# Rework of the Newton refinement in the triangular inverse, and of the partition placement of Z, E and the scan operands for the backward direction

A Trainium2 kernel in Tile, reviewed for correctness before it was run.

## The reference

~~~python
import jax
import jax.numpy as jnp
from jax import lax
import numpy as np
D_MODEL = 2048
BATCH = 1
SEQ = 256
DEPTH = 1
GRID_W = 64
CTX_LEN = 256
HEAD_DIM = 64
D_RWKV = D_MODEL // 2
N_RWKV_HEADS = D_RWKV // HEAD_DIM
D_CONV = D_MODEL // 4
D_FOURIER = D_MODEL // 4
N_FOURIER_GROUPS = D_FOURIER // HEAD_DIM
D_MIX = D_RWKV + D_CONV + D_FOURIER
DECAY_LORA = 96
ICLR_LORA = 96
GATE_LORA = 256
D_FF = ((8 * D_MODEL + 3 * 256 - 1) // (3 * 256)) * 256
N_MOD = 6
RMS_EPS = 1e-6
GN_EPS = 64e-5
KK_EPS = 1e-12
R0 = 0
K0 = R0 + D_RWKV
V0 = K0 + D_RWKV
WD0 = V0 + D_RWKV
AD0 = WD0 + DECAY_LORA
GD0 = AD0 + ICLR_LORA
RW_COLS = GD0 + GATE_LORA
CG0 = RW_COLS
CX0 = CG0 + D_CONV
CB0 = CX0 + D_CONV
FT0 = CB0 + D_CONV
D_IN = FT0 + D_FOURIER
kernel_name = "hybrid_rwkv7_shortconv_fnet_dit"
def rms_norm(x, g):
    xf = x.astype(jnp.float32)
    y = xf * lax.rsqrt(jnp.mean(xf * xf, axis=-1, keepdims=True) + RMS_EPS)
    return (y * g.astype(jnp.float32)).astype(x.dtype)
def adaln(cvec, w, b):
    m = jax.nn.silu(cvec) @ w + b
    return jnp.split(m[:, None, :], N_MOD, axis=-1)
def modulate(h, shift, scale):
    return h * (1.0 + scale) + shift
def conv3(u, w):
    pad = [(0, 0)] * (u.ndim - 2) + [(1, 1), (0, 0)]
    up = jnp.pad(u, pad)
    return up[..., :-2, :] * w[0] + up[..., 1:-1, :] * w[1] + up[..., 2:, :] * w[2]
def grid_conv3(u, w):
    b, l, ch = u.shape
    rows = l // GRID_W
    return conv3(u.reshape(b, rows, GRID_W, ch), w).reshape(b, l, ch)
def rwkv_streams(rw, dec_w0, dec_up, iclr_a0, iclr_up, k_k, k_a):
    rw = rw.astype(jnp.float32)
    b, l = rw.shape[:2]
    def heads(t):
        return t.reshape(b, l, N_RWKV_HEADS, HEAD_DIM)
    r = rw[..., R0:K0]
    k = rw[..., K0:V0]
    v = rw[..., V0:WD0]
    wd = jnp.tanh(rw[..., WD0:AD0])
    ad = rw[..., AD0:GD0]
    gd = rw[..., GD0:RW_COLS]
    kk = heads(k * k_k)
    kk = kk / jnp.maximum(jnp.sqrt(jnp.sum(kk * kk, axis=-1, keepdims=True)), KK_EPS)
    per_dir = []
    for d in range(2):
        w_log = -jax.nn.softplus(-(dec_w0[d] + wd @ dec_up[d])) - 0.5
        a = jax.nn.sigmoid(iclr_a0[d] + ad @ iclr_up[d])
        kd = k * (1.0 + (a - 1.0) * k_a)
        per_dir.append((heads(jnp.exp(-jnp.exp(w_log))), heads(kd), heads(a)))
    return heads(r), heads(v), kk, per_dir, gd
def wkv_scan(r, w, k, v, kk, a, s0, reverse):
    def step(s, inp):
        r_t, w_t, k_t, v_t, kk_t, a_t = inp
        sa = jnp.einsum('bhij,bhj->bhi', s, -kk_t)
        s = (s * w_t[:, :, None, :] + sa[..., None] * (kk_t * a_t)[:, :, None, :]
             + v_t[..., None] * k_t[:, :, None, :])
        return s, jnp.einsum('bhij,bhj->bhi', s, r_t)
    xs = tuple(jnp.moveaxis(t, 1, 0) for t in (r, w, k, v, kk, a))
    s_fin, ys = lax.scan(step, s0, xs, reverse=reverse)
    return jnp.moveaxis(ys, 0, 1), s_fin
def rwkv_mix(streams, s0, ln_w, ln_b, r_k, g_up):
    r, v, kk, per_dir, gd = streams
    (wf, kf, af), (wb, kb, ab) = per_dir
    yf, sf = wkv_scan(r, wf, kf, v, kk, af, s0[0], False)
    yb, sb = wkv_scan(r, wb, kb, v, kk, ab, s0[1], True)
    y = yf + yb
    mu = jnp.mean(y, axis=-1, keepdims=True)
    var = jnp.mean(jnp.square(y - mu), axis=-1, keepdims=True)
    y = ((y - mu) * lax.rsqrt(var + GN_EPS) * ln_w.reshape(N_RWKV_HEADS, HEAD_DIM)
         + ln_b.reshape(N_RWKV_HEADS, HEAD_DIM))
    y = y + jnp.sum(r * (kf + kb) * r_k, axis=-1, keepdims=True) * v
    b, l = y.shape[:2]
    g = jax.nn.sigmoid(gd) @ g_up
    return y.reshape(b, l, D_RWKV) * g, (sf, sb)
def short_conv_mix(p, conv_w, conv_fn):
    return p[..., CB0:FT0] * conv_fn(p[..., CG0:CX0] * p[..., CX0:CB0], conv_w)
def fourier_mix(p):
    u = p[..., FT0:D_IN].astype(jnp.float32)
    b, l = u.shape[:2]
    u = u.reshape(b, l, N_FOURIER_GROUPS, HEAD_DIM)
    y = jnp.fft.fftn(u, axes=(1, 3), norm='ortho').real
    return y.reshape(b, l, D_FOURIER).astype(p.dtype)
def ffn(h, wg, wu, wd):
    return (jax.nn.silu(h @ wg) * (h @ wu)) @ wd
def setup_inputs(seed: int = 0) -> dict:
    key = jax.random.key(seed)
    ks = jax.random.split(key, 32)
    f32 = jnp.float32
    def nrm(k, shape, s):
        return jax.random.normal(k, shape, f32) * s
    L = DEPTH
    left = jax.random.uniform(ks[8], (L, 1, RW_COLS), f32, 0.0, 0.4)
    right = jax.random.uniform(ks[9], (L, 1, RW_COLS), f32, 0.0, 0.4)
    rw_shift = jnp.concatenate([left, 1.0 - 0.5 * (left + right), right], axis=1)
    return {
        'x': nrm(ks[0], (BATCH, SEQ, D_MODEL), 1.0),
        'c': nrm(ks[1], (BATCH, D_MODEL), 1.0),
        'ctx': nrm(ks[2], (BATCH, CTX_LEN, D_MODEL), 1.0),
        'c_ctx': nrm(ks[3], (D_MODEL,), 1.0),
        'w_mod': nrm(ks[4], (L, D_MODEL, N_MOD * D_MODEL), 0.5 * D_MODEL ** -0.5),
        'b_mod': nrm(ks[5], (L, N_MOD * D_MODEL), 0.02),
        'norm_mix': 1.0 + nrm(ks[6], (L, D_MODEL), 0.05),
        'w_in': nrm(ks[7], (L, D_MODEL, D_IN), D_MODEL ** -0.5),
        'rw_shift': rw_shift,
        'dec_w0': jax.random.uniform(ks[10], (L, 2, D_RWKV), f32, -6.0, 1.0),
        'dec_up': nrm(ks[11], (L, 2, DECAY_LORA, D_RWKV), 0.5 * DECAY_LORA ** -0.5),
        'iclr_a0': nrm(ks[12], (L, 2, D_RWKV), 0.1),
        'iclr_up': nrm(ks[13], (L, 2, ICLR_LORA, D_RWKV), 0.5 * ICLR_LORA ** -0.5),
        'k_k': 0.85 + nrm(ks[14], (L, D_RWKV), 0.05),
        'k_a': 1.0 + nrm(ks[15], (L, D_RWKV), 0.05),
        'r_k': nrm(ks[16], (L, N_RWKV_HEADS, HEAD_DIM), 0.1),
        'ln_w': 1.0 + nrm(ks[17], (L, D_RWKV), 0.05),
        'ln_b': nrm(ks[18], (L, D_RWKV), 0.02),
        'g_up': nrm(ks[19], (L, GATE_LORA, D_RWKV), GATE_LORA ** -0.5),
        'conv_w': nrm(ks[20], (L, 3, D_CONV), 0.5),
        'w_out': nrm(ks[21], (L, D_MIX, D_MODEL), D_MIX ** -0.5),
        'norm_ffn': 1.0 + nrm(ks[22], (L, D_MODEL), 0.05),
        'w_gate': nrm(ks[23], (L, D_MODEL, D_FF), D_MODEL ** -0.5),
        'w_up': nrm(ks[24], (L, D_MODEL, D_FF), D_MODEL ** -0.5),
        'w_down': nrm(ks[25], (L, D_FF, D_MODEL), D_FF ** -0.5),
        'norm_final': 1.0 + nrm(ks[26], (D_MODEL,), 0.05),
    }
def reference(x, c, ctx, c_ctx, w_mod, b_mod, norm_mix, w_in, rw_shift, dec_w0, dec_up,
              iclr_a0, iclr_up, k_k, k_a, r_k, ln_w, ln_b, g_up, conv_w, w_out,
              norm_ffn, w_gate, w_up, w_down, norm_final):
    xc = ctx
    s_zero = jnp.zeros((ctx.shape[0], N_RWKV_HEADS, HEAD_DIM, HEAD_DIM), jnp.float32)
    for i in range(DEPTH):
        sh1, sc1, ga1, sh2, sc2, ga2 = adaln(c, w_mod[i], b_mod[i])
        csh1, csc1, cga1, csh2, csc2, cga2 = adaln(c_ctx[None, :], w_mod[i], b_mod[i])
        px = modulate(rms_norm(x, norm_mix[i]), sh1, sc1) @ w_in[i]
        pc = modulate(rms_norm(xc, norm_mix[i]), csh1, csc1) @ w_in[i]
        rw_args = (dec_w0[i], dec_up[i], iclr_a0[i], iclr_up[i], k_k[i], k_a[i])
        out_args = (ln_w[i], ln_b[i], r_k[i], g_up[i])
        yc_rw, s_ctx = rwkv_mix(rwkv_streams(conv3(pc[..., :RW_COLS], rw_shift[i]), *rw_args),
                                (s_zero, s_zero), *out_args)
        yx_rw, _ = rwkv_mix(rwkv_streams(conv3(px[..., :RW_COLS], rw_shift[i]), *rw_args),
                            s_ctx, *out_args)
        yx = jnp.concatenate([yx_rw.astype(px.dtype),
                              short_conv_mix(px, conv_w[i], grid_conv3),
                              fourier_mix(px)], axis=-1) @ w_out[i]
        x = x + ga1 * yx
        x = x + ga2 * ffn(modulate(rms_norm(x, norm_ffn[i]), sh2, sc2),
                          w_gate[i], w_up[i], w_down[i])
        if i < DEPTH - 1:
            yc = jnp.concatenate([yc_rw.astype(pc.dtype),
                                  short_conv_mix(pc, conv_w[i], conv3),
                                  fourier_mix(pc)], axis=-1) @ w_out[i]
            xc = xc + cga1 * yc
            xc = xc + cga2 * ffn(modulate(rms_norm(xc, norm_ffn[i]), csh2, csc2),
                                 w_gate[i], w_up[i], w_down[i])
    return rms_norm(x, norm_final)
_drawn_inputs = setup_inputs
def setup_inputs(seed=0):
    import zlib
    import numpy as np
    out = dict(_drawn_inputs(seed))
    spreads = {}
    factors = {'norm_mix': 2.807,
     'dec_up': 8.0,
     'iclr_a0': 8.0,
     'k_k': 135.279,
     'k_a': 4.868,
     'ln_w': 52.359,
     'ln_b': 193.051,
     'norm_ffn': 3.758,
     'c_ctx': 3.702}
    for name, (base, spread) in spreads.items():
        noise = np.random.default_rng([zlib.crc32(name.encode()), seed]).standard_normal(out[name].shape)
        drawn = base * np.exp(spread * noise) if base else spread * noise
        out[name] = jnp.asarray(drawn.astype(out[name].dtype))
    for name, factor in factors.items():
        out[name] = (out[name] * factor).astype(out[name].dtype)
    return out
~~~

## The kernel before

This version passed the check below.

Parts that the change does not touch are left out, as marked.

~~~python
from contextlib import ExitStack
import numpy as np
import concourse.bacc as bacc
import concourse.bass as bass
import concourse.tile as tile
from concourse import mybir
from concourse.bass_utils import run_bass_kernel_spmd
F32 = mybir.dt.float32
F32R = mybir.dt.float32r
F16 = mybir.dt.float16
AF = mybir.ActivationFunctionType
ALU = mybir.AluOpType
PSUM = bass.MemoryType.PSUM
P = 128
D = 2048
KT = D // P
L = 256
NP = 8
C = 64
NC = L // C
FF = 5632
NFF = FF // P
EC = float(np.exp(-0.5))
RMS_EPS = 1e-6
GN_EPS = 64e-5
KK_EPS = 1e-12
HN = slice(96, 112)
HV = (slice(0, 64), slice(64, 128))
WD0, AD0, GD0, CG0, CX0, CB0, FT0 = 3072, 3168, 3264, 3520, 4032, 4544, 5056
NA = 5
WA_COLS = 192 + NA * P
WM_CH = 512
G4 = 4
NV = 3
GM = 4
LOG = 1
WMB = 4
SMB = 2
WSB = 3
FILL = 0.65
ROUND_C = 2.2
ROUND_L = 2.1
IDLE = 2
ROUND_T = 2.0
GNW = 4
PERIOD = 15
MVR = 0.9
HOLD = 8
# ... lines 49 to 58 left out
VC = Cols()
# ... lines 60 to 64 left out
CC = Cols()
for _n, _w in (("ident", P), ("selc", 2), ("bmean", P), ("i64", C), ("strict", 2 * C), ("incl", 2 * C), ("scanm", L + 1),
               ("sel", NP * 16), ("me", 1), ("mo", 1), ("meh", 1), ("moh", 1),
               ("mehn", 1), ("mohn", 1), ("one", 2)):
    CC.add(_n, _w)
DC = Cols()
for _n, _w in (("cd", P), ("sd", P), ("cl", 2 * L), ("sl", 2 * L)):
    DC.add(_n, _w)
def make_consts():
# ... lines 74 to 82 left out
    two = lambda m: np.concatenate([m, m], 0)
    put("i64", two(np.eye(C)))
    sm = np.zeros((P, 2, 6, C), np.float32)
    for l in range(6):
# ... lines 87 to 98 left out
    put("scanm", np.tile((np.arange(L + 1) % C != 0)[None], (P, 1)).astype(np.float32))
# ... lines 100 to 126 left out
def pack_inputs(inp):
# ... lines 128 to 131 left out
    o["xin"] = xc.reshape(2 * L, KT, P).transpose(2, 1, 0)
    o["cc"] = np.stack([fm(g["c_ctx"]), fm(g["c"][0])], 2)
    wm = g["w_mod"][0].reshape(KT, P, 6, KT, P)
    o["wma"] = wm[:, :, 0:2].transpose(3, 1, 0, 2, 4).reshape(KT, P, KT, 2 * P)
# ... lines 136 to 151 left out
    v = np.zeros((P, VC.n), np.float32)
    def put(name, a, rows=P):
        s, e = VC.at[name]
        v[:rows, s:e] = a.reshape(rows, e - s)
    put("b_mod", g["b_mod"][0].reshape(6 * KT, P).T)
    for n in ("norm_mix", "norm_ffn"):
# ... lines 158 to 173 left out
class Builder:
# ... lines 175 to 179 left out
    def t(self, pool, shape, dt, tag, bufs=None):
        self.uid += 1
        kw = {} if bufs is None else {"bufs": bufs}
        return pool.tile(list(shape), dt, tag=tag, name=f"{tag}_{self.uid}", **kw)
    def wide(self, dt):
        return self.t(self.cp, [P, KT, L + 2], dt, "XH0")
    def dump(self, name, ap):
        if name in self.dbg:
            self.nc.sync.dma_start(self.dbg[name], ap)
    def vec(self, name, i=None, n=1, rows=P):
        s, e = VC.at[name]
        if i is None:
            return self.vecs[:rows, s:e]
        return self.vecs[:rows, s + i:s + i + n]
    def cst(self, name, i=0, n=None, rows=slice(0, P)):
        s, e = CC.at[name]
        return self.consts[rows, s + i:(e if n is None else s + i + n)]
    def mm(self, out, lhsT, rhs, start, stop):
        self.last = self.nc.tensor.matmul(out, lhsT=lhsT, rhs=rhs, start=start, stop=stop)
# ... lines 199 to 220 left out
    def split(self, hi, lo, src, he, le):
        if he is self.nc.scalar:
            he.copy(hi, src)
        else:
            he.tensor_copy(hi, src)
        le.tensor_tensor(lo, src, hi.bitcast(F32), op=ALU.subtract)
    def wblock(self, src, n, g, pool, tag="w32", bufs=None):
        w = self.t(pool, [P, g, P], F32, tag, bufs)
# ... lines 229 to 234 left out
    def headsel(self, p, slot):
        t = self.adT[HN, P * slot:P * slot + P]
        self.nc.gpsimd.tensor_copy(t.rearrange("k (h i) -> k h i", h=2),
                                   self.cst("ident", 96 + 2 * p, 2, HN).unsqueeze(2).to_broadcast([16, 2, C]))
        return t
    def rsqrt(self, out, v, tmp):
# ... lines 241 to 250 left out
    def rms_finish(self, sums, pool, pspool, n, tag, scaled=False):
# ... lines 252 to 262 left out
        for j in range(4):
            self.mm(p3[:, j * m:j * m + m], self.cst("ident", 32 * j, 1).to_broadcast([P, P]), r, True, True)
        return p3
    def conv3(self, out, ps, taps, groups, glen):
# ... lines 267 to 274 left out
    def build(self, stop_after=None):
        tc, nc, a = self.tc, self.nc, self.a
        with ExitStack() as base:
            cp = base.enter_context(tc.tile_pool(name="cp", bufs=1))
            self.cp = cp
            self.cct = self.t(cp, [P, KT, 2], F32, "cct")
            self.vecs = self.t(cp, [P, VC.n], F32, "vecs")
            self.consts = self.t(cp, [P, CC.n], F32, "consts")
            nc.sync.dma_start(self.cct, a["cc"])
            self.XH = [self.wide(F32R)[:, :, :L], self.t(cp, [P, KT, L], F32R, "XH1")]
            self.XL = [self.t(cp, [P, KT, L], F32R, f"XL{s}") for s in range(2)]
            self.mod = self.t(cp, [P, 4, KT], F32, "mod")
            self.ones32 = self.t(cp, [P, 32], F32, "ones32")
            nc.gpsimd.memset(self.ones32, 1.0)
            with ExitStack() as kvs:
                kv = kvs.enter_context(tc.tile_pool(name="kv", bufs=1, side="right"))
# ... lines 291 to 300 left out
                if True:
                    with ExitStack() as pa:
                        self.phase_a(pa)
                    if stop_after == "A":
                        return
                    self.wst = kvs.enter_context(tc.tile_pool(name="wst", bufs=WSB, reuse_waits="tile"))
                    self.mp = kvs.enter_context(tc.tile_pool(name="mp", bufs=1, reuse_waits="tile"))
                    self.pj = kvs.enter_context(tc.tile_pool(name="pj", bufs=2, space=PSUM, reuse_waits="tile"))
                    self.pp = kvs.enter_context(tc.tile_pool(name="pp", bufs=2, space=PSUM, reuse_waits="tile"))
                    self.iv = kvs.enter_context(tc.tile_pool(name="iv", bufs=1, space=PSUM, reuse_waits="tile"))
                    self.ps = kvs.enter_context(tc.tile_pool(name="pst", bufs=1, space=PSUM, reuse_waits="tile"))
                    self.phase_kv()
                    if stop_after == "Mk":
                        return
                    with tc.manual_schedule(engines={mybir.EngineType.PE}):
                        self.recurrence()
                if stop_after == "M":
                    return
            with ExitStack() as pf:
                self.phase_ffn(pf)
    def small_prep(self, pa):
        nc, cp = self.nc, self.cp
        self.hw0 = self.t(cp, [P, 16], F32, "hw0")
        self.ha0 = self.t(cp, [P, 16], F32, "ha0")
        nc.vector.tensor_scalar_mul(self.hw0, self.vec("dec_w0"), 0.5)
        nc.vector.tensor_scalar_mul(self.ha0, self.vec("iclr_a0"), 0.5)
        ka = self.vec("k_a")
        self.ab = self.t(cp, [P, 4, NP], F32, "ab")
        c = self.cst
        ts = nc.vector.tensor_scalar
        ts(self.ab[:, 0], ka, c("moh"), c("meh"), op0=ALU.mult, op1=ALU.add)
        ts(self.ab[:, 1], ka, c("mohn"), c("mo"), op0=ALU.mult, op1=ALU.add)
        nc.vector.tensor_scalar_add(self.ab[:, 1], self.ab[:, 1], c("meh"))
        ts(self.ab[:, 2], ka, c("meh"), c("moh"), op0=ALU.mult, op1=ALU.add)
        ts(self.ab[:, 3], ka, c("mehn"), c("me"), op0=ALU.mult, op1=ALU.add)
        nc.vector.tensor_scalar_add(self.ab[:, 3], self.ab[:, 3], c("moh"))
        self.kab = self.t(cp, [P, 2, NP], F32, "kab")
        nc.vector.tensor_scalar_mul(self.kab[:, 0], ka, 0.5)
        ts(self.kab[:, 1], ka, -1.0, 2.0, op0=ALU.mult, op1=ALU.add)
        self.i16 = self.t(cp, [P, C], F16, "i16")
        nc.vector.tensor_copy(self.i16, self.cst("i64"))
        self.m16 = self.t(cp, [P, 14, C], F16, "m16")
        for h in range(2):
            m32 = self.t(pa, [P, 7 * C], F32, "wa")
            nc.sync.dma_start(m32, self.a["masks"][:, 7 * C * h:7 * C * h + 7 * C])
            nc.gpsimd.tensor_copy(self.m16[:, 7 * h:7 * h + 7].rearrange("p a b -> p (a b)"), m32)
    def phase_a(self, st):
        tc, nc, a = self.tc, self.nc, self.a
        pa = st.enter_context(tc.tile_pool(name="pa", bufs=2))
        ps = st.enter_context(tc.tile_pool(name="psA", bufs=1, space=PSUM))
        x32 = [self.t(pa, [P, 2 * L], F32, f"x32_{k}", 1) for k in range(KT)]
        for k in range(KT):
            nc.sync.dma_start(x32[k], a["xin"][:, k])
        n0 = P + 2
        nc.sync.dma_start(self.consts[:, :n0], a["consts"][:, :n0])
        nc.sync.dma_start(self.vecs, a["vecs"])
        sc = self.sc = self.t(self.cp, [P, KT, 32], F32, "sc")
        th = self.t(pa, [P, KT, 2], F32, "th", 1)
        nc.gpsimd.memset(sc, 0.0)
        nc.scalar.activation(th, self.cct, AF.Tanh, scale=0.5)
        nc.vector.scalar_tensor_tensor(th, th, 1.0, self.cct, op0=ALU.add, op1=ALU.mult)
        nc.vector.tensor_scalar_mul(sc[:, :, 0:2], th, 0.5)
        pst = self.t(ps, [P, 2 * L], F32, "pacc5")
        for k in range(KT):
            sq = self.t(pa, [P, 2 * L], F32, "xn", 3)
            if k % 2:
                nc.scalar.square(sq, x32[k])
            else:
                nc.vector.tensor_tensor(sq, x32[k], x32[k], op=ALU.mult)
            self.rms_add(pst, sq, k)
        prs = self.rms_finish(pst, pa, ps, 2 * L, "pacc6")
        rstd = self.t(pa, [P, 2 * L], F32, "rstd", 1)
        nc.vector.tensor_copy(rstd, prs)
        widths = [96, 96] + [P] * NA
        offs = np.cumsum([0] + widths)
        acc = [self.t(ps, [P, 2 * L], F32, f"pacc{b}") for b in range(2 + NA)]
        bm = self.vec("b_mod").rearrange("p (j k) -> p j k", j=6)
        for k in range(KT):
            am = self.t(pa, [P, 2 * P], F32, "am")
            pmk = self.t(ps, [P, 2 * L], F32, "pmod")
            for h in range(KT // GM):
                wm = self.t(pa, [P, GM, 2 * P], F32, "wm", 24 // GM)
                nc.sync.dma_start(wm, a["wma"][k, :, GM * h:GM * h + GM])
                for j in range(GM):
# ... lines 385 to 387 left out
            if k == 4:
                nc.sync.dma_start(self.consts[:, n0:], a["consts"][:, n0:])
                self.small_prep(pa)
            nc.vector.tensor_copy(am, pmk[:, :2 * P])
            for h in range(2):
                self.mm(pmk[:, 2 * P + 2 * h:2 * P + 2 * h + 2], am[:, P * h:P * h + P], self.cst("selc"), True, True)
            m4 = self.t(pa, [P, 2, 2], F32, "m4")
            nc.vector.tensor_tensor(m4, pmk[:, 2 * P:2 * P + 4].rearrange("p (j s) -> p j s", j=2),
                                    bm[:, 0:2, k].unsqueeze(2).to_broadcast([P, 2, 2]), op=ALU.add)
            nc.vector.tensor_scalar(m4[:, 1], m4[:, 1], 1.0, self.vec("norm_mix", k), op0=ALU.add, op1=ALU.mult)
            xn = self.t(pa, [P, 2 * L], F32, "xn", 3)
            nc.vector.tensor_tensor(xn, x32[k], rstd, op=ALU.mult)
            for s in range(2):
                sl = slice(s * L, s * L + L)
                nc.scalar.activation(xn[:, sl], xn[:, sl], AF.Identity, bias=m4[:, 0, s:s + 1], scale=m4[:, 1, s:s + 1])
                self.split(self.XH[s][:, k], self.XL[s][:, k], xn[:, sl], nc.scalar, nc.vector)
            wa = self.t(pa, [P, WA_COLS], F32, "wa", 2)
            nc.sync.dma_start(wa, a["wia"][k])
            wh = self.t(pa, [P, WA_COLS], F32R, "wh", 2)
            wl = self.t(pa, [P, WA_COLS], F32R, "wl", 2)
            self.split(wh, wl, wa, nc.vector, nc.gpsimd)
            for b in (*range(5, 2 + NA), *range(5)):
# ... lines 410 to 424 left out
    def project(self, blk, streams):
        try:
            g = self.project_steps(blk, streams)
            while True:
                next(g)
        except StopIteration as e:
# ... lines 431 to 439 left out
    def phase_kv(self):
# ... lines 441 to 448 left out
        for p in range(NP):
            sq = self.t(self.mp, [P, 2 * L], F32, "bkt", 4)
            for s, kk in ((0, self.kctx), (1, self.klat)):
                nc.scalar.activation(sq[:, s * L:s * L + L], kk[p] if s == 0 else kk[:, p], AF.Square, scale=self.vec("k_k", p))
            self.mm(pss[HN], self.cst("sel", 16 * p, 16), sq, p == 0, p == NP - 1)
        sv, tmp = (self.t(self.mp, [P, 2 * L], F32, "bk", 2)[HN] for _ in range(2))
        nc.vector.tensor_scalar_max(sv, pss[HN], KK_EPS * KK_EPS)
# ... lines 456 to 469 left out
    def query(self, p):
        pj = yield from self.project_steps(self.blk_r + p, (1,))
        self.conv3(self.Y[:, p], pj[:, :L], self.vec("sh_rkv", 3 * p, 3), 1, L)
        self.queried = p + 1
    def bc4(self, ap):
        return ap.unsqueeze(1).to_broadcast([ap.shape[0], NC, ap.shape[1]])
    def rw_prep(self, st):
        nc, mp, cst = self.nc, self.mp, self.cst
        V, S, G, T = nc.vector, nc.scalar, nc.gpsimd, self.t
        p, s = st["p"], st["s"]
# ... lines 480 to 484 left out
        NQ = 2 if s else 1
        pk = T(self.pp, [P, 2 * L], F32, "pp")
        self.mm(pk[:, :L], self.headsel(p, p % 2), self.rn[:, tok], True, True)
        kk = T(mp, [P, L], F32, "kk")
        V.scalar_tensor_tensor(kk, k32, self.vec("k_k", p), pk[:, :L], op0=ALU.mult, op1=ALU.mult)
        u = [T(mp, [P, L], F32, f"u{i}") for i in range(2)]
        S.copy(u[0][HV[0]], kk[HV[0]])
        S.copy(u[0][HV[1]], k32[HV[1]])
        S.copy(u[1][HV[0]], k32[HV[0]])
        S.copy(u[1][HV[1]], kk[HV[1]])
        lora = T(mp, [96, 4, P], F32, "lora")
        nc.sync.dma_start(lora, self.a["lora"][p])
        exps = []
        for d in range(2):
            pl = T(self.pp, [P, 2 * L], F32, "pp")
            self.mm(pl[:, :L], lora[:, d], self.wdT[:96, tok], True, True)
            self.mm(pl[:, L:], lora[:, 2 + d], self.adT[:96, tok], True, True)
            exps.append(self.rw_decay(st, d, pl))
            yield (1.27, 0.85)[d]
        while self.done < st["n"] - 1:
            yield 0.0
        UV = st["UV"] = T(mp, [P, 2, 2, NC, C], F32, "UV", 2)
        pv = T(self.pp, [P, 2 * L], F32, "pp")
        for c in range(NC):
            cs = slice(c * C, c * C + C)
            for h in range(2):
                self.mm(pv[HV[1 - h], cs], v32[HV[h], cs], cst("i64", rows=HV[h]), True, True)
        self.taken += 1 - s
        for h in range(2):
            src = ch(pv[HV[1 - h], :L])
            S.copy(UV[HV[1 - h], h, 0], src)
            S.copy(UV[HV[1 - h], h, 1], src)
        st["Z"] = T(mp, [P, 2, NC, C], F32, "Z", 2)
        st["PC"] = T(mp, [P, 2 * NC], F32, "pc", 2)
# ... lines 519 to 521 left out
        for d in range(2):
            inc, exc, pi = exps[d]()
            aq = T(self.kv, [P, NC, 2 * C], F32, "aq", 4)
            st["AQ"].append(aq)
            V.tensor_tensor(aq[:, :, 0:C], exc, ch(kk), op=ALU.mult)
            if s:
# ... lines 528 to 530 left out
            for i in range(2):
                f = T(mp, [P, L], F32, "f", 2)
                G.tensor_scalar(f, st["TA"][d], self.ab[:, 2 * i, p:p + 1], self.ab[:, 2 * i + 1, p:p + 1],
                                op0=ALU.mult, op1=ALU.add)
                G.tensor_tensor(f, f, u[i], op=ALU.mult)
                V.tensor_tensor(bk[:, :, i], ch(f), ch(pi), op=ALU.mult)
        yield 0.5
        for _ in range(IDLE):
            yield 0.0
        for d in range(2):
            bk, aq = bks[d], st["AQ"][d]
            ga = []
            mq = T(self.kv, [P, 2, NC, C], F32, "mq", 4) if s else None
            st["MQ"].append(mq)
            pgs = [T(self.pp, [P, NC, NQ * C], F32, "pp") for _ in range(2)]
            for c in range(NC):
                for h in range(2):
                    self.mm(pgs[h][:, c], bk[HV[h], c].rearrange("p i t -> p (i t)"), aq[HV[h], c, :NQ * C], True, True)
            for h in range(2):
                pg = pgs[h]
                gt = T(mp, [P, NC, C], F32, f"ga{h}", 4)
                V.tensor_tensor(gt, pg[:, :, 0:C], self.bc4(cst("strict", C * d, C)), op=ALU.mult)
                ga.append(gt)
                if s:
                    V.tensor_tensor(mq[:, h], pg[:, :, C:], self.bc4(cst("incl", C * d, C)), op=ALU.mult)
            st["GA"].append(ga)
            yield 1.0 if s else 0.6
        for d in range(2):
            pt = T(self.pp, [P, NC, P], F32, "pp")
            for c in range(NC):
                nc.tensor.transpose(pt[:, c], bks[d][:, c].rearrange("p i t -> p (i t)"), cst("ident"))
            bkt = T(mp, [P, NC, P], F32, "bkt", 4)
            st["BKT"].append(bkt)
            S.copy(bkt, pt)
        yield 0.86
        pz = T(self.pp, [P, 2, NC, C], F32, "pp")
        for d in range(2):
            ga = st["GA"][d]
            for c in range(NC):
                for h in range(2):
                    self.mm(pz[HV[h], d, c], ga[h][HV[1 - h], c], UV[HV[1 - h], h, d, c], True, True)
        S.mul(st["Z"], pz, -1.0)
        yield 1.2
        if s:
            tb = T(mp, [P, L], F32, "f", 2)
            G.tensor_tensor(tb, st["TA"][0], st["TA"][1], op=ALU.add)
            G.tensor_scalar(tb, tb, self.kab[:, 0, p:p + 1], self.kab[:, 1, p:p + 1], op0=ALU.mult, op1=ALU.add)
            G.tensor_tensor(tb, tb, k32, op=ALU.mult)
            V.scalar_tensor_tensor(tb, self.Y[:, p], self.vec("r_k", p), tb, op0=ALU.mult, op1=ALU.mult)
            yield 0.0
            yield 0.0
            pb = T(self.pp, [P, 2 * L], F32, "pp")
            self.mm(pb[:, :L], cst("bmean"), tb, True, True)
            V.scalar_tensor_tensor(v32, pb[:, :L], float(C), v32, op0=ALU.mult, op1=ALU.mult)
            G.tensor_scalar_add(v32, v32, self.vec("ln_b", p))
            yield 0.42
    def rw_decay(self, st, d, pl):
        nc, mp, cst = self.nc, self.mp, self.cst
        V, S, G, T = nc.vector, nc.scalar, nc.gpsimd, self.t
        p = st["p"]
        ch = lambda ap: ap.rearrange("p (c t) -> p c t", t=C)
        tw = T(mp, [P, L], F32, "tw", 1)
        ta = T(mp, [P, L], F32, "ta", 2)
        S.activation(tw, pl[:, :L], AF.Tanh, bias=self.hw0[:, 8 * d + p:8 * d + p + 1], scale=0.5)
        S.activation(ta, pl[:, L:], AF.Tanh, bias=self.ha0[:, 8 * d + p:8 * d + p + 1], scale=0.5)
        st["TA"].append(ta)
        S.activation(tw, tw, AF.Identity, bias=1.0)
        sm = T(mp, [P, L], F32, "sm", SMB)
        if d == 0:
            V.tensor_tensor_scan(sm, cst("scanm", 0, L), tw, 0.0, op0=ALU.mult, op1=ALU.add)
        else:
            V.tensor_tensor_scan(sm[:, ::-1], cst("scanm", 1, L)[:, ::-1], tw[:, ::-1], 0.0,
                                 op0=ALU.mult, op1=ALU.add)
        def exps():
            px = T(mp, [P, NC, C + 1], F32, "px", 1)
            pc = st["PC"][:, NC * d:NC * d + NC]
            one = 0 if d == 0 else C
            G.memset(px[:, :, one:one + 1], 1.0)
            inc = px[:, :, 1 - d:C + 1 - d]
            exc = px[:, :, d:C + d]
            S.activation(inc, ch(sm), AF.Exp, scale=-0.5 * EC)
            G.tensor_copy(pc, px[:, :, 0 if d else C])
            S.activation(sm, sm, AF.Exp, scale=0.5 * EC)
            return inc, exc, sm
        return exps
    def rw_inverse(self, st, d):
        nc, mp, cst = self.nc, self.mp, self.cst
        V, S, G, T = nc.vector, nc.scalar, nc.gpsimd, self.t
        while len(st["GA"]) <= d or self.inverted[d] < st["n"]:
            yield 0.0
        ga = st["GA"][d]
        msk = lambda l: self.bc4(self.m16[:, 6 * d + l])
        quads = [(c, h) for c in range(NC) for h in range(2)]
        im = T(mp, [P, NC, C], F16, f"im{d}")
        for h in range(2):
            (G, V)[h].tensor_tensor(im[HV[h]], ga[h][HV[h]], self.bc4(cst("i64", rows=HV[h])), op=ALU.add)
        for h in range(2):
            G.tensor_tensor(ga[h][HV[h]], ga[h][HV[h]], self.bc4(cst("i64", rows=HV[h])), op=ALU.add)
        yield 0.0
        pq = T(self.iv, [P, NC, C], F32, f"iv{d}")
        for c, h in quads:
            self.mm(pq[HV[h], c], im[HV[h], c], self.i16[HV[h]], True, True)
        xe = T(mp, [P, 2, NC, C], F16, f"de{d}")
        V.tensor_tensor(xe[:, 0], pq, msk(0), op=ALU.mult)
        V.tensor_tensor(xe[:, 1], im, self.bc4(self.m16[:, 12 + d]), op=ALU.mult)
        yield 0.12
        sx = T(mp, [P, NC, C], F16, f"sx{d}")
        for l in range(1, 6):
            pd = T(self.iv, [P, 2, NC, C], F32, f"iv{d}")
            for c, h in quads:
                self.mm(pd[HV[h], 0, c], im[HV[h], c], xe[HV[h], 0, c], True, True)
            self.lastv = V.tensor_tensor(sx, pd[:, 0], msk(l), op=ALU.mult)
            yield 0.12
            for c, h in quads:
                self.mm(pd[HV[h], 1, c], sx[HV[h], c], xe[HV[h], 1, c], True, True)
            for c, h in quads:
                self.mm(pd[HV[h], 0, c], xe[HV[h], 1, c], sx[HV[h], c], True, True)
            if l < 5:
                S.copy(xe, pd)
            else:
                d32 = T(mp, [P, NC, C], F32, "d32")
                e32 = T(mp, [P, NC, C], F32, f"e32{d}", 2)
                S.copy(d32, pd[:, 0])
                S.copy(e32, pd[:, 1])
            yield 0.34
        pr = T(self.iv, [P, 2, NC, C], F32, f"iv{d}")
        for c, h in quads:
            self.mm(pr[HV[h], 0, c], ga[h][HV[h], c], d32[HV[h], c], True, True)
        r = T(mp, [P, NC, C], F32, "idm")
        V.tensor_tensor(r, self.bc4(cst("i64")), pr[:, 0], op=ALU.subtract)
        yield 0.6
        for c, h in quads:
            self.mm(pr[HV[h], 1, c], r[HV[h], c], e32[HV[h], c], True, True)
        V.tensor_tensor(e32, e32, pr[:, 1], op=ALU.add)
        st["E"][d] = e32
        self.inverted[d] += 1
        yield 0.6
    def rw_scan(self, st):
        nc, mp = self.nc, self.mp
        V, S, T = nc.vector, nc.scalar, self.t
        while self.done < st["n"] or None in st["E"]:
            yield 0.0
        yield 0.0
        p, s, UV, Z, AQ, E, BKT, PC = (st[k] for k in ("p", "s", "UV", "Z", "AQ", "E", "BKT", "PC"))
        W = self.wend[:, p] if s else None
        Ws = [W]
        for i in range(NC):
            cc = (i, NC - 1 - i)
            two = slice(i, 2 * NC - i, 2 * NC - 1 - 2 * i)
            zz = Z.rearrange("p d c t -> p (d c) t")[:, two]
            if W is None:
                rhs = zz
            else:
                pa = T(self.ps, [P, 2, C], F32, "st")
                for d in range(2):
                    for h in range(2):
                        self.mm(pa[HV[h], d], AQ[d][HV[h], cc[d], 0:C], W[HV[h], d], True, True)
                rhs = T(mp, [P, 2, C], F32, "rhs", 2)
                self.lastv = V.tensor_tensor(rhs, zz, pa, op=ALU.subtract)
                yield 0.29
            pu = T(self.ps, [P, 2, C], F32, "st")
            for d in range(2):
                for h in range(2):
                    self.mm(pu[HV[h], d], E[d][HV[h], cc[d]], rhs[HV[h], d], True, True)
            for h in range(2):
                u = UV[HV[h], h].rearrange("p d c t -> p (d c) t")[:, two]
                if h == 0:
                    self.lastv = V.tensor_copy(u, pu[HV[h]])
                else:
                    S.copy(u, pu[HV[h]])
            yield 0.29
            if s and i == NC - 1:
                break
            pw = T(self.ps, [P, 2, C], F32, "st")
            for d in range(2):
                for h in range(2):
                    self.mm(pw[HV[h], d], BKT[d][:, cc[d], C * h:C * h + C], UV[:, h, d, cc[d]], True, True)
            Wn = self.wend[:, p] if not s and i == NC - 1 else T(mp, [P, 2, C], F32, "w", 4)
            pc = PC[:, two].unsqueeze(2).to_broadcast([P, 2, C])
            if W is None:
                V.tensor_tensor(Wn, pw, pc, op=ALU.mult)
            else:
                V.tensor_tensor(Wn, pw, W, op=ALU.add)
                self.lastv = V.tensor_tensor(Wn, Wn, pc, op=ALU.mult)
            W = Wn
            Ws.append(W)
            yield 0.29
        if s:
            yield from self.rw_out(st, Ws)
        self.done += 1
        if s and p == 3:
            yield from self.group_norm(0, 4)
        if s and p == 6:
            yield from self.group_norm(4, 7)
        if s and p == 7:
            self.closing = True
            for _ in self.mv:
                pass
            yield from self.group_norm(7, 8)
    def rw_out(self, st, Ws):
        nc = self.nc
        p, UV, AQ, MQ = (st[k] for k in ("p", "UV", "AQ", "MQ"))
        py = self.t(self.ps, [P, 2 * L], F32, "acc")
        for c in range(NC):
            for d in range(2):
                w = Ws[c if d == 0 else NC - 1 - c]
                for h in range(2):
                    self.mm(py[HV[h], c * C:c * C + C], UV[:, h, d, c], MQ[d][:, h, c], d == 0, False)
                for h in range(2):
                    self.mm(py[HV[h], c * C:c * C + C], w[HV[h], d], AQ[d][HV[h], c, C:], False, d == 1)
        y = self.Y[:, p]
        nc.scalar.copy(y, py[:, :L])
        yield 2.2
        self.mm(py[:, L:], self.cst("bmean"), y, True, True)
        nc.vector.tensor_tensor(y, y, py[:, L:], op=ALU.subtract)
        nc.scalar.square(self.klat[:, p], y)
        yield 0.42
    def recurrence(self):
# ... lines 749 to 759 left out
        while live or n < 2 * NP:
            wait -= 1
            if wait <= 0 and n < 2 * NP and not any(k == "prep" for k, _ in live):
                st = {"n": n, "p": n % NP, "s": n // NP, "AQ": [], "BKT": [], "MQ": [], "GA": [], "TA": [],
                      "E": [None, None]}
                live += [("scan", self.rw_scan(st)), ("inv", self.rw_inverse(st, 0)), ("inv", self.rw_inverse(st, 1)),
# ... lines 766 to 791 left out
    def fillers(self):
        nc, cst, a = self.nc, self.cst, self.a
        V, S, G, T = nc.vector, nc.scalar, nc.gpsimd, self.t
        blk = self.blk_f
# ... lines 796 to 802 left out
        self.Y = self.wide(F32)[:, :, :L]
        ar = T(self.cp, [P, KT, L], F32, "XL0")
        self.sg = T(self.mp, [P, 2, L], F32, "sg")
        for p in range(NP):
            yield from self.query(p)
        for j in range(2):
            self.conv3(self.sg[:, j], (yield from proj()), self.vec("sh_gd", 3 * j, 3), 1, L)
            S.activation(self.sg[:, j], self.sg[:, j], AF.Tanh, scale=0.5)
            G.tensor_scalar(self.sg[:, j], self.sg[:, j], 0.5, 0.5, op0=ALU.mult, op1=ALU.add)
        self.gated = True
        for j in range(4):
            cg, cv = ar[:, 12], ar[:, 13]
            S.copy(cg, (yield from proj()))
            V.tensor_tensor(cg, cg, (yield from proj()), op=ALU.mult)
            self.conv3(cv, cg, self.vec("conv_w", 3 * j, 3), 4, 64)
# ... lines 818 to 822 left out
        for j in range(4):
            u = ar[:, 12]
            S.copy(u, (yield from proj()))
            yield None
            tt = ar[:, 14:16]
            p1 = T(self.pj, [P, 2, 2 * P], F32, "pj")
            for b in range(2):
                self.mm(p1[:, b], u[:, b * P:b * P + P], cds, True, True)
            V.tensor_copy(tt, p1)
            yield None
# ... lines 833 to 838 left out
            yield 2.5
            S.copy(self.Y[:, 12 + j], p2[:, :L])
        yield from self.out_proj()
    def group_norm(self, p0, p1):
        nc, cst = self.nc, self.cst
        V, T = nc.vector, self.t
        while not self.gated:
# ... lines 846 to 848 left out
        for p in range(p0, p1):
            self.mm(pss[HN, :L], cst("sel", 16 * p, 16), self.klat[:, p], p == p0, p == p1 - 1)
        sv, tmp, rn = (self.klat[HN, j] for j in range(3))
        V.tensor_scalar(sv, pss[HN, :L], 1.0 / C, GN_EPS, op0=ALU.mult, op1=ALU.add)
# ... lines 853 to 856 left out
        for p in range(p0, p1):
# ... lines 858 to 860 left out
            for j in range(2):
                self.mm(pg[:, L:], gup[:, j], self.sg[:, j], j == 0, j == 1)
            self.mm(pg[:, :L], self.headsel(p, 2 + p % 2), rn, True, True)
            y = self.Y[:, p]
            V.tensor_tensor(y, y, pg[:, :L], op=ALU.mult)
# ... lines 866 to 871 left out
    def out_proj(self):
        nc, V, G, T = self.nc, self.nc.vector, self.nc.gpsimd, self.t
        YH = T(self.cp, [P, KT, L], F32R, "XH1")
        YL = T(self.cp, [P, KT, L], F32R, "XL1")
        self.X1 = T(self.cp, [P, KT, L], F32, "XL0")
        nc.sync.dma_start(self.X1, self.a["xin"][:, :, L:])
        def add(n, pj):
# ... lines 879 to 902 left out
        V.scalar_tensor_tensor(self.mod[:, 2], self.mod[:, 2], 1.0, self.vec("norm_ffn"), op0=ALU.add, op1=ALU.mult)
        nc.scalar.copy(uh[:, :, L:], self.mod[:, 1].unsqueeze(2).to_broadcast([P, KT, 2]))
        x1ps = T(self.ps, [P, 2 * L], F32, "acc")
        banks = ((self.pj, "pj"), (self.iv, "iv0"), (self.pj, "pj"), (self.iv, "iv1"))
        sqs = []
        for n0 in range(0, KT, G4):
            h, lo = self.wblock(self.a["wout"][n0:n0 + G4, :, k].rearrange("n p c -> p n c"), G4, G4, self.wst, "wm", WMB)
            for j in range(G4):
                pj = T(banks[j][0], [P, 2 * L], F32, banks[j][1])[:, :L]
                self.mm3(pj, h[:, j], lo[:, j], YH[:, k], YL[:, k], True, True)
                add(n0 + j, pj)
                sqs.append(T(self.mp, [P, L], F32, ("u0", "u1", "kk", "tw")[j]))
# ... lines 915 to 924 left out
        self.lasts = si.ins
        self.x1s = T(self.cp, [P, C], F32, "x1s")
        V.tensor_scalar(self.x1s, x1ps[:, :C], 1.0 / D, RMS_EPS, op0=ALU.mult, op1=ALU.add)
    def modvecs(self):
        nc, T = self.nc, self.t
        V = nc.vector
        for i in range(3 * D // WM_CH):
# ... lines 932 to 942 left out
            pm = T(self.pj, [P, 2 * L], F32, "pj")
            self.mod_columns(i, pm, lambda j: acc[:, P * j:P * j + P], self.cst("one"), 0)
            yield 0.8
    def mod_columns(self, i, pm, cols, ones, s):
        npc = WM_CH // P
        bm = self.vec("b_mod").rearrange("p (j k) -> p j k", j=6)
        for j in range(npc):
            self.mm(pm[:, 2 * j:2 * j + 2], cols(j), ones, True, True)
        g, o = divmod(i * npc, KT)
        self.nc.vector.tensor_tensor(self.mod[:, g, o:o + npc],
# ... lines 953 to 965 left out
    def modvec_end(self, i):
        acc = self.ar[:, 2 * (i % 2):2 * (i % 2) + 2]
        pm = self.t(self.modps, [P, 2 * L], F32, self.modtag)
        self.mod_columns(i, pm, lambda j: acc[:, j // 2, P * (j % 2):P * (j % 2) + P], self.cst("one"), 0)
    def phase_ffn(self, st):
        tc, nc, a = self.tc, self.nc, self.a
        V, S, G, T = nc.vector, nc.scalar, nc.gpsimd, self.t
        fp = st.enter_context(tc.tile_pool(name="fp", bufs=2, reuse_waits="tile"))
        wsf = st.enter_context(tc.tile_pool(name="wsf", bufs=3, reuse_waits="tile"))
        fps = st.enter_context(tc.tile_pool(name="fps", bufs=2, space=PSUM, reuse_waits="tile"))
        X1 = self.X1
        XH = T(self.cp, [P, KT, L], F32R, "XH1")
        XL = T(self.cp, [P, KT, L], F32R, "XL1")
        self.modps, self.modtag = fps, "st"
        T(fp, [P, 48], F32, "gap", 1)
        HH = T(fp, [P, NFF, L], F32R, "HH", 1)
        HL = T(fp, [P, NFF, L], F32R, "HL", 1)
        uh = self.uh
        ul = HL[:, NFF - 17:].rearrange("p f t -> p (f t)")[:, :KT * (L + 2)].rearrange("p (k t) -> p k t", k=KT)
        V.tensor_tensor(ul[:, :, L:], self.mod[:, 1].unsqueeze(2).to_broadcast([P, KT, 2]),
                        uh[:, :, L:].bitcast(F32), op=ALU.subtract)
        for k in range(KT):
            V.scalar_tensor_tensor(ul[:, k, :L], X1[:, k], self.mod[:, 2, k:k + 1], uh[:, k, :L].bitcast(F32),
                                   op0=ALU.mult, op1=ALU.subtract)
        self.heng = lambda n: nc.scalar
        self.cnt = 0
        self.leng = lambda n: nc.gpsimd if n <= 10 or n % 3 == 0 else nc.vector
        def gate_up(fs, xh, xl, norm=None):
            pgu = [T(fps, [P, 2 * L], F32, f"gu{w}")[:, :xh.shape[2]] for _ in fs for w in range(2)]
            for g in range(0, KT, G8):
                for i, f in enumerate(fs):
                    for w in range(2):
# ... lines 998 to 1002 left out
                        if norm is not None and (g, i, w) == (0, 0, 1):
                            S.copy(norm, self.rms_finish(self.x1s, fp, fps, L, "st", True))
            return pgu
        for f in range(NFF):
            if f == 0:
                rs = T(fp, [P, L], F32, "rs", 1)
                pgs = gate_up((0, 1), uh, ul, rs)
                for k in range(KT):
# ... lines 1011 to 1013 left out
                    S.activation(XH[:, k], xn, AF.Identity, bias=bias)
                    V.scalar_tensor_tensor(XL[:, k], xn, bias, XH[:, k].bitcast(F32), op0=ALU.add, op1=ALU.subtract)
                self.ar = self.wide(F32)[:, :, :L]
            sg = T(fp, [P, L], F32, "sg")
            if f < 2:
                pg, pu = pgs[2 * f:2 * f + 2]
                b = T(fp, [P, 2], F32, "b")
                V.tensor_copy(b[:, 0:1], pg[:, L:L + 1])
# ... lines 1022 to 1060 left out
_INS = ("xin", "cc", "wma", "wmb", "wia", "wib", "lora", "gup", "wout", "wgu", "wdn", "vecs",
        "consts", "dft", "masks")
def kernel(**inputs):
    arrays = pack_inputs(inputs)
    nc = bacc.Bacc("TRN2", target_bir_lowering=False, num_devices=1)
    aps = {n: nc.dram_tensor(n, arrays[n].shape, F32, kind="ExternalInput").ap() for n in _INS}
    out = nc.dram_tensor("out", (P, KT, L), F32, kind="ExternalOutput").ap()
# ... lines 1068 to 1073 left out
~~~

## The change

The refinement step forms `2I - D - N^T D`, so one matmul yields the finished inverse and a ScalarE copy replaces the in-place vector add. The two GpSimd adds of the identity into `ga` disappear. With the whole inverse arriving in PSUM, the backward direction can keep its heads in swapped partition halves through Z, the state product and E. The four matmuls of a scan step then address all four 64×64 tiles of the PE array instead of only two.

~~~diff
--- before.py
+++ after.py
@@ -336,8 +336,10 @@
         nc.vector.tensor_scalar_add(self.ab[:, 3], self.ab[:, 3], c("moh"))
         self.kab = self.t(cp, [P, 2, NP], F32, "kab")
         nc.vector.tensor_scalar_mul(self.kab[:, 0], ka, 0.5)
         ts(self.kab[:, 1], ka, -1.0, 2.0, op0=ALU.mult, op1=ALU.add)
+        self.i2 = self.t(cp, [P, C], F32, "i2")
+        nc.vector.tensor_scalar_mul(self.i2, self.cst("i64"), 2.0)
         self.i16 = self.t(cp, [P, C], F16, "i16")
         nc.vector.tensor_copy(self.i16, self.cst("i64"))
         self.m16 = self.t(cp, [P, 14, C], F16, "m16")
         for h in range(2):
@@ -563,13 +565,13 @@
             st["BKT"].append(bkt)
             S.copy(bkt, pt)
         yield 0.86
         pz = T(self.pp, [P, 2, NC, C], F32, "pp")
-        for d in range(2):
-            ga = st["GA"][d]
-            for c in range(NC):
+        for c in range(NC):
+            for d in range(2):
+                ga = st["GA"][d]
                 for h in range(2):
-                    self.mm(pz[HV[h], d, c], ga[h][HV[1 - h], c], UV[HV[1 - h], h, d, c], True, True)
+                    self.mm(pz[HV[(h + d) % 2], d, c], ga[h][HV[1 - h], c], UV[HV[1 - h], h, d, c], True, True)
         S.mul(st["Z"], pz, -1.0)
         yield 1.2
         if s:
             tb = T(mp, [P, L], F32, "f", 2)
@@ -623,10 +625,8 @@
         quads = [(c, h) for c in range(NC) for h in range(2)]
         im = T(mp, [P, NC, C], F16, f"im{d}")
         for h in range(2):
             (G, V)[h].tensor_tensor(im[HV[h]], ga[h][HV[h]], self.bc4(cst("i64", rows=HV[h])), op=ALU.add)
-        for h in range(2):
-            G.tensor_tensor(ga[h][HV[h]], ga[h][HV[h]], self.bc4(cst("i64", rows=HV[h])), op=ALU.add)
         yield 0.0
         pq = T(self.iv, [P, NC, C], F32, f"iv{d}")
         for c, h in quads:
             self.mm(pq[HV[h], c], im[HV[h], c], self.i16[HV[h]], True, True)
@@ -652,17 +652,19 @@
                 e32 = T(mp, [P, NC, C], F32, f"e32{d}", 2)
                 S.copy(d32, pd[:, 0])
                 S.copy(e32, pd[:, 1])
             yield 0.34
+        r = T(mp, [P, NC, C], F32, "idm")
+        G.tensor_tensor(r, self.bc4(self.i2), d32, op=ALU.subtract)
+        yield 0.0
         pr = T(self.iv, [P, 2, NC, C], F32, f"iv{d}")
         for c, h in quads:
             self.mm(pr[HV[h], 0, c], ga[h][HV[h], c], d32[HV[h], c], True, True)
-        r = T(mp, [P, NC, C], F32, "idm")
-        V.tensor_tensor(r, self.bc4(cst("i64")), pr[:, 0], op=ALU.subtract)
+        V.tensor_tensor(r, r, pr[:, 0], op=ALU.subtract)
         yield 0.6
         for c, h in quads:
-            self.mm(pr[HV[h], 1, c], r[HV[h], c], e32[HV[h], c], True, True)
-        V.tensor_tensor(e32, e32, pr[:, 1], op=ALU.add)
+            self.mm(pr[HV[(h + d) % 2], 1, c], r[HV[h], c], e32[HV[h], c], True, True)
+        S.copy(e32, pr[:, 1])
         st["E"][d] = e32
         self.inverted[d] += 1
         yield 0.6
     def rw_scan(self, st):
@@ -683,16 +685,17 @@
             else:
                 pa = T(self.ps, [P, 2, C], F32, "st")
                 for d in range(2):
                     for h in range(2):
-                        self.mm(pa[HV[h], d], AQ[d][HV[h], cc[d], 0:C], W[HV[h], d], True, True)
+                        self.mm(pa[HV[(h + d) % 2], d], AQ[d][HV[h], cc[d], 0:C], W[HV[h], d], True, True)
                 rhs = T(mp, [P, 2, C], F32, "rhs", 2)
                 self.lastv = V.tensor_tensor(rhs, zz, pa, op=ALU.subtract)
                 yield 0.29
             pu = T(self.ps, [P, 2, C], F32, "st")
             for d in range(2):
                 for h in range(2):
-                    self.mm(pu[HV[h], d], E[d][HV[h], cc[d]], rhs[HV[h], d], True, True)
+                    g = HV[(h + d) % 2]
+                    self.mm(pu[HV[h], d], E[d][g, cc[d]], rhs[g, d], True, True)
             for h in range(2):
                 u = UV[HV[h], h].rearrange("p d c t -> p (d c) t")[:, two]
                 if h == 0:
                     self.lastv = V.tensor_copy(u, pu[HV[h]])
~~~

## The check

The check is the build for the chip, then a run in the instruction-level simulator with its race detector on. The run must end, and the outputs must be finite and agree with the reference within bounds. The ways it can end:

A. it passes
B. a data race: two accesses to the same memory (SBUF, PSUM or DRAM) that nothing orders, a PSUM bank conflict among them
C. a semaphore race: a wait that different increments can meet, or an increment or clear that is not ordered with a wait and can change what the wait sees
D. deadlock or hang: instructions wait on each other for ever, whether the build finds the cycle, the simulator stops, or the run times out
E. NaN or inf turns up in an output or on the way
F. wrong values: finite, but they differ from the reference by more than the check allows
G. a read of memory that was never written or still holds another tile's data, or an access out of bounds
H. the build refuses the kernel: no space, an operand or instruction that the hardware rules do not allow, or a check of the builder such as low-precision accumulation
I. the chip stops the program with an error

## The review, before the run

**Algebra of the inverse.** Safe. `ga[h][HV[h]]` now stays N. `r = 2I - d32 - N^T d32` equals the old residual plus I, so `r^T e32` equals the old `e32 + r_old^T e32`. The `pz` matmuls read only `ga[h][HV[1 - h]]`, so nothing else needed the added identity. All operands are F32 and the rounding is of the same order as before.

**Swapped halves.** Consistent. For d=1, head h sits in `HV[1-h]` of:
- `pz`, and so `Z`;
- `pa`, and so `rhs`;
- `pr[:, 1]`, and so `e32`.

The `pu` matmul reads `E[d][g, cc[d]]` and `rhs[g, d]` with `g = HV[(h + d) % 2]` and writes back to `HV[h]`. UV, W, BKT, AQ and MQ keep their layout. With `W is None`, `zz` comes straight from Z and is swapped the same way.

**In-place e32.** All eight `pr[.., 1, c]` matmuls read `e32` before `S.copy(e32, pr[:, 1])` writes it. Tile sees that write-after-read.

**Slots.** `idm` and `d32` have one slot each, shared by both directions. `r` is now first written one step before the `pr` matmuls. If the round-robin keeps the two coroutines in order, the first direction's `pr[:, 1]` matmuls precede the second's in PE order. The second `r` then waits on earlier PE work only, so there is no cycle. The loop itself is only partly shown.

**Initialisation and space.** `i2` is written after the second constants DMA, like `i16`. It costs 256 bytes per partition in `cp`. SBUF looks well filled, so a small space risk remains. GpSimd reads only SBUF (`i2`, `d32`). Every two-input vector operation starts at partition 0.

**PSUM banks.** Eight are in use: pj 2, pp 2, iv0, iv1, st, acc. No new tag was added.

**Row tiles against banks.** This is the least trusted place. Write each matmul as (row half → output half).
- The old `pz` used only (1→0) and (0→1). The old `pa`, `pu` and `pr` used only (0→0) and (1→1). Each half of a bank was written by a single 64-row tile.
- The new `pz`, per chunk, issues (1→0), (0→1), (1→1), (0→0). The tile is 2·4·64·4 = 2048 bytes, exactly one bank. The second and third matmuls are adjacent, use disjoint PE rows, and write the same bank on partitions 64–127. The fourth and the next chunk's first do the same on partitions 0–63.
- The new `pa` issues (0→0), (1→1), (0→1), (1→0) into one 512-byte `st` tile. The second and third again meet on partitions 64–127.
- The new `pu` issues (0→0), (1→1), (1→0), (0→1), also in one `st` bank. The first and third meet on partitions 0–63, and the second and fourth on 64–127.
- `pr[:, 1]` is not affected. Each direction has its own bank and a one-to-one map, and the vector subtract separates it from `pr[:, 0]`.

The columns are disjoint, but that does not help. The Trainium skill's "PSUM — Partial Sum Buffer" page says different row tiles may not access one bank at the same time. It reports a collision error for two TensorE writes from different row tiles into one bank and quadrant, at four or more fp32 columns; here there are 64. The skill's "TensorE: Matmul & The Clock Gate" page describes matmuls on separate row groups as concurrent, with outputs spread over as many banks as there are row tiles. Nothing in these loops separates the pairs: no dependency, no engine between them, no second bank. By contrast, `pgs` gives each row half its own bank.

The remaining doubt is whether the race detector treats two matmuls from one in-order PE queue as concurrent. If it does not, the values are right and the version passes.

Chances: A 0.39, B 0.47, C 0.01, D 0.03, E 0.01, F 0.03, G 0.01, H 0.04, I 0.01.

Forecast: B.

## The result

The version failed with a data race.

~~~text
PsumBankConflict: PSUM bank conflict (core 0): PE WRITE(pp_393_2743) and the earlier PE WRITE(pp_393_2743) both use PSUM bank 2, partitions 64-95, and nothing orders them: the earlier instruction is PE instruction #1723 and engine PE is only synchronized with PE instructions through #1673. PSUM collision: two Tensor Engine matmuls from different row tiles (stationary operands at SBUF partitions 0 and 64, tiling mode 64x64) write the same PSUM bank quadrant (partitions 64-127 and 64-127) without ordering. The PE array runs different row tiles of one tiling mode concurrently; on trn2 this is NRT error 1004 (PSUM_COLLISION) at 4 or more fp32 columns per matmul and silently wrong sums at 1-2 columns. Order the two with a semaphore wait, or put them on different banks. (neuron-cc's scheduler fences such pairs, in a pass concourse does not run; Tile serializes the accesses to each PSUM bank.)
Prior Instruction I-2745 :  PE Matmult out=[dt.float32@pp_393_2743_set+32768:[[512, 64], [1, 64]]] in=[dt.float32@UV_345_2484_set+512:[[1024, 64], [1, 64]], dt.float32@ga1_371_2616_set:[[256, 64], [1, 64]]] start_tensor_calc=True stop_tensor_calc=True tile_size=(64, 64) tile_position=(0, 64) 
Current Instruction I-2746 :  PE Matmult out=[dt.float32@pp_393_2743_set+33024:[[512, 64], [1, 64]]] in=[dt.float32@UV_345_2484_set+65792:[[1024, 64], [1, 64]], dt.float32@ga0_375_2649_set+16384:[[256, 64], [1, 64]]] start_tensor_calc=True stop_tensor_calc=True tile_size=(64, 64) tile_position=(64, 64) 
~~~

## The repair

A later version passed the same check. Against the failing version:

~~~diff
--- before.py
+++ after.py
@@ -560,23 +560,23 @@
         for d in range(2):
             pt = T(self.pp, [P, NC, P], F32, "pp")
             for c in range(NC):
                 nc.tensor.transpose(pt[:, c], bks[d][:, c].rearrange("p i t -> p (i t)"), cst("ident"))
             bkt = T(mp, [P, NC, P], F32, "bkt", 4)
             st["BKT"].append(bkt)
             S.copy(bkt, pt)
         yield 0.86
         pz = T(self.pp, [P, 2, NC, C], F32, "pp")
-        for c in range(NC):
-            for d in range(2):
-                ga = st["GA"][d]
+        for d in range(2):
+            ga = st["GA"][d]
+            for c in range(NC):
                 for h in range(2):
-                    self.mm(pz[HV[(h + d) % 2], d, c], ga[h][HV[1 - h], c], UV[HV[1 - h], h, d, c], True, True)
+                    self.mm(pz[HV[h], d, c], ga[h][HV[1 - h], c], UV[HV[1 - h], h, d, c], True, True)
         S.mul(st["Z"], pz, -1.0)
         yield 1.2
         if s:
             tb = T(mp, [P, L], F32, "f", 2)
             G.tensor_tensor(tb, st["TA"][0], st["TA"][1], op=ALU.add)
             G.tensor_scalar(tb, tb, self.kab[:, 0, p:p + 1], self.kab[:, 1, p:p + 1], op0=ALU.mult, op1=ALU.add)
             G.tensor_tensor(tb, tb, k32, op=ALU.mult)
             V.scalar_tensor_tensor(tb, self.Y[:, p], self.vec("r_k", p), tb, op0=ALU.mult, op1=ALU.mult)
             yield 0.0
@@ -656,19 +656,19 @@
         r = T(mp, [P, NC, C], F32, "idm")
         G.tensor_tensor(r, self.bc4(self.i2), d32, op=ALU.subtract)
         yield 0.0
         pr = T(self.iv, [P, 2, NC, C], F32, f"iv{d}")
         for c, h in quads:
             self.mm(pr[HV[h], 0, c], ga[h][HV[h], c], d32[HV[h], c], True, True)
         V.tensor_tensor(r, r, pr[:, 0], op=ALU.subtract)
         yield 0.6
         for c, h in quads:
-            self.mm(pr[HV[(h + d) % 2], 1, c], r[HV[h], c], e32[HV[h], c], True, True)
+            self.mm(pr[HV[h], 1, c], r[HV[h], c], e32[HV[h], c], True, True)
         S.copy(e32, pr[:, 1])
         st["E"][d] = e32
         self.inverted[d] += 1
         yield 0.6
     def rw_scan(self, st):
         nc, mp = self.nc, self.mp
         V, S, T = nc.vector, nc.scalar, self.t
         while self.done < st["n"] or None in st["E"]:
             yield 0.0
@@ -680,27 +680,26 @@
             cc = (i, NC - 1 - i)
             two = slice(i, 2 * NC - i, 2 * NC - 1 - 2 * i)
             zz = Z.rearrange("p d c t -> p (d c) t")[:, two]
             if W is None:
                 rhs = zz
             else:
                 pa = T(self.ps, [P, 2, C], F32, "st")
                 for d in range(2):
                     for h in range(2):
-                        self.mm(pa[HV[(h + d) % 2], d], AQ[d][HV[h], cc[d], 0:C], W[HV[h], d], True, True)
+                        self.mm(pa[HV[h], d], AQ[d][HV[h], cc[d], 0:C], W[HV[h], d], True, True)
                 rhs = T(mp, [P, 2, C], F32, "rhs", 2)
                 self.lastv = V.tensor_tensor(rhs, zz, pa, op=ALU.subtract)
                 yield 0.29
             pu = T(self.ps, [P, 2, C], F32, "st")
             for d in range(2):
                 for h in range(2):
-                    g = HV[(h + d) % 2]
-                    self.mm(pu[HV[h], d], E[d][g, cc[d]], rhs[g, d], True, True)
+                    self.mm(pu[HV[h], d], E[d][HV[h], cc[d]], rhs[HV[h], d], True, True)
             for h in range(2):
                 u = UV[HV[h], h].rearrange("p d c t -> p (d c) t")[:, two]
                 if h == 0:
                     self.lastv = V.tensor_copy(u, pu[HV[h]])
                 else:
                     S.copy(u, pu[HV[h]])
             yield 0.29
             if s and i == NC - 1:
                 break
~~~

## Which parts matter

Each of these was run through the same check:

- only the part of the repair at lines 569 to 573 (from `for c in range(NC):`) of the failing version: failed with a data race ("PsumBankConflict: PSUM bank conflict (core 0): PE WRITE(st_491_3485) and the earlier PE WRITE(st_491_3485) both use PSUM bank 7, partitions 0-31, and nothing orders them: the earlier instruction is PE instruction #2473 and engine PE is only synchronized with PE instructions through #2424. PSUM collision: two Tensor Engine matmuls from different row tiles (stationary operands at SBUF partitions 0 and 64, tiling mode 64x64) write the same PSUM bank quadrant (partitions 0-63 and 0-63) without ordering. The PE array runs different row tiles of one tiling mod")
- the repair without its part at lines 665 to 665 (from `self.mm(pr[HV[(h + d) % 2], 1, c], r[HV[h], c], e32[HV[h], c], True, T`) of the failing version: gave wrong values ("output 0 (1, 256, 2048): relative error 4.878e-02 (under 2e-2 is asked for); farthest at (0, 218, 96): 4.67559289932251 for 5.437595367431641")
- the repair without its part at lines 689 to 689 (from `self.mm(pa[HV[(h + d) % 2], d], AQ[d][HV[h], cc[d], 0:C], W[HV[h], d],`) of the failing version: failed with a data race ("PsumBankConflict: PSUM bank conflict (core 0): PE WRITE(st_505_3595) and the earlier PE WRITE(st_505_3595) both use PSUM bank 7, partitions 64-95, and nothing orders them: the earlier instruction is PE instruction #2596 and engine PE is only synchronized with PE instructions through #2534. PSUM collision: two Tensor Engine matmuls from different row tiles (stationary operands at SBUF partitions 64 and 0, tiling mode 64x64) write the same PSUM bank quadrant (partitions 64-127 and 64-127) without ordering. The PE array runs different row tiles of one tilin")
- the repair without its part at lines 696 to 697 (from `g = HV[(h + d) % 2]`) of the failing version: failed with a data race ("PsumBankConflict: PSUM bank conflict (core 0): PE WRITE(st_491_3485) and the earlier PE WRITE(st_491_3485) both use PSUM bank 7, partitions 0-31, and nothing orders them: the earlier instruction is PE instruction #2473 and engine PE is only synchronized with PE instructions through #2424. PSUM collision: two Tensor Engine matmuls from different row tiles (stationary operands at SBUF partitions 0 and 64, tiling mode 64x64) write the same PSUM bank quadrant (partitions 0-63 and 0-63) without ordering. The PE array runs different row tiles of one tiling mod")
- only the part of the repair at lines 665 to 665 (from `self.mm(pr[HV[(h + d) % 2], 1, c], r[HV[h], c], e32[HV[h], c], True, T`) of the failing version: failed with a data race, as before
- only the part of the repair at lines 689 to 689 (from `self.mm(pa[HV[(h + d) % 2], d], AQ[d][HV[h], cc[d], 0:C], W[HV[h], d],`) of the failing version: failed with a data race, as before

## Why

**The fault.** The change flips the output half for the backward direction, for example `self.mm(pz[HV[(h + d) % 2], d, c], ga[h][HV[1 - h], c], UV[HV[1 - h], h, d, c], True, True)`. There and in `pa` the row half still follows `h` alone; in `pu` the output half stays and the row half is flipped instead. One half of a PSUM bank is therefore written from both 64-row tiles of the PE array.

**The reported pair.** `pz` has 2·4·64 = 512 fp32 per partition, which is one bank.
- The prior matmul has output offset 32768 = 64·512, so it writes partition 64, column 0. `UV` has 1024 elements per partition, so offset 512 is partition 0 with h=1, d=0, c=0. Its tile position is (0, 64).
- The current matmul has output offset 33024 = 32768 + 256, so it writes partition 64, column 256, which is d=1, c=0. `UV` offset 65792 = 65536 + 256 is partition 64 with h=0, d=1. Its tile position is (64, 64).

These are the second and third matmuls of the loop body at c=0. They use disjoint rows, the same bank and the same partitions 64–127. The earlier one is PE instruction #1723, and PE is synchronised with itself only through #1673. Disjoint columns do not excuse the pair, because the conflict is counted per bank and quadrant.

**The same pattern in the scan.**
- `pu` issues (row half → output half) 0→0, 1→1, 1→0, 0→1. With only the `pz` part repaired, the run fails on an `st` tile at partitions 0–63, stationary operands at 0 and 64. That fits the first and third `pu` matmuls. Leaving out only the `pu` part gives the same message.
- `pa` issues 0→0, 1→1, 0→1, 1→0. Leaving out only its part fails at partitions 64–127, stationary operands at 64 and 0, which fits the second and third `pa` matmuls.

**What the repair does.** Restoring `HV[h]` as the output half in `pz` and `pa`, and as the row half in `pu`, ties each half of the bank to one row tile within each of these groups. This is a cure: the concurrent writers to one quadrant are gone. It gives up using all four 64×64 tiles in these groups. Each of the three parts is a separate race site. The `pu` and `pa` runs show this directly. Leaving out only the `pz` part was not run, but every run that kept the changed `pz`, the partial repairs of `pr` and `pa` included, raced as before.

**The `pr` line.** `self.mm(pr[HV[(h + d) % 2], 1, c], r[HV[h], c], e32[HV[h], c], True, True)` does not race. For d=1 it crosses halves in a bank that `pr[:, 0]` wrote, but `V.tensor_tensor(r, r, pr[:, 0], op=ALU.subtract)` lies between the two groups. The repair without this part gave wrong values, relative error 4.878e-02. E for d=1 was then swapped while `rhs` was not. The line must be reverted for layout, not for ordering.

**Lines without a part in it.** `i2`, the residual `2I - D - N^T D`, `S.copy(e32, pr[:, 1])` and the dropped GpSimd adds all remain in the passing version.

**Not settled.** The repair also returns the `pz` loop to d-outer order. By the code, the order is not what matters: with the swapped index, 0→1 and 1→1 would still meet in one bank, and with `HV[h]` they would not in either order (of these, only the repair's d-outer loop with `HV[h]` was run). Keeping the swap with one bank per row half might also work (not run). The message says Tile serializes the accesses to each PSUM bank, yet this pair had no order. Why is not shown; `recurrence` runs under `tc.manual_schedule` for PE.

## On a chip

Yes. The Trainium skill's "PSUM — Partial Sum Buffer" page reports that two TensorE writes from different row tiles into one bank and quadrant raise error 1004 at four or more fp32 columns per matmul, and these write 64. This rests on that page and on the tool message, which says the same; no chip run of this kernel is shown.

## The review in hindsight

The forecast was right, and its mechanism is the one the tool reported. The deciding step was to write each matmul as a pair of row half and output half. From that came "The second and third matmuls are adjacent, use disjoint PE rows, and write the same bank on partitions 64–127", which is exactly the reported pair. Its lists for `pa` and `pu` fit the later partial runs too. Its finding that `pr[:, 1]` is not affected is borne out by the run without that part, which gave wrong values and no race.

The review left 0.39 on a pass, from doubt whether the race detector treats matmuls on one in-order PE queue as concurrent. The PSUM page it cited says that matmuls start and complete in program order, and still reports the collision between row tiles. In-order issue therefore does not make the pair safe on a chip; what the detector makes of it the page does not say. One slip had no consequence: not every two-input vector operation starts at partition 0, since the untouched add into `im[HV[h]]` starts at partition 64 for h=1.

## What to carry to other kernels

When a change moves a matmul's output to another partition half, or its operands to another row half, list (row tile → bank and quadrant) for every matmul that writes the banks concerned. Two different row tiles of one tiling mode must not meet in one bank and quadrant without an ordering wait or an explicit drain between them. Disjoint columns and program order on the PE queue are not such an ordering; a separate bank per row tile avoids the meeting. A real dependency through another engine between the two groups, as with `pr[:, 0]` and `pr[:, 1]` here, was accepted.
